# A change to a kernel

A Trainium2 kernel in raw Bass. Each change is traced through the code before it is run; then its result is given, and at the end why.

## The inputs

From the reference program:

~~~python
D_MODEL = 1024
BATCH = 1
SEQ = 512
DEPTH = 1
N_META = 16
HEAD_DIM = 64
FOX_HEADS = 8
FOX_WIDTH = FOX_HEADS * HEAD_DIM
RWKV_HEADS = 8
RWKV_WIDTH = RWKV_HEADS * HEAD_DIM
DECAY_LORA = 64
AAA_LORA = 64
GATE_LORA = 160
ATTN_BLOCK = 128
PEER_HEADS = 8
PEER_QDIM = 256
N_KEYS = 128
N_EXPERTS = N_KEYS * N_KEYS
PEER_TOPK = 16
PEER_CHUNK = 128
NORM_EPS = 1e-6
RWKV_GN_EPS = 64e-5
MASK_VALUE = -1e30
FOX_COLS = 3 * FOX_WIDTH + FOX_HEADS
RWKV_COLS = 3 * RWKV_WIDTH + DECAY_LORA + AAA_LORA + GATE_LORA
GATE_COLS = 2 * D_MODEL
IN_COLS = FOX_COLS + RWKV_COLS + GATE_COLS
kernel_name = 'fox_rwkv7_peer_hybrid_block'
_drawn_inputs = setup_inputs
def setup_inputs(seed: int = 0) -> dict:
    key = jax.random.key(seed)
    ks = iter(jax.random.split(key, 32))
    L = DEPTH
    def nrm(shape, scale):
        return scale * jax.random.normal(next(ks), shape, jnp.float32)
    def uni(shape, lo, hi):
        return jax.random.uniform(next(ks), shape, jnp.float32, lo, hi)
    return {
        'x': nrm((BATCH, SEQ, D_MODEL), 1.0),
        'meta_tokens': nrm((N_META, D_MODEL), 1.0),
        'norm1_g': 1.0 + nrm((L, D_MODEL), 0.02),
        'w_in': nrm((L, D_MODEL, IN_COLS), D_MODEL ** -0.5),
        'fox_q_norm': 1.0 + nrm((L, FOX_HEADS, HEAD_DIM), 0.02),
        'fox_k_norm': 1.0 + nrm((L, FOX_HEADS, HEAD_DIM), 0.02),
        'fox_f_bias': 4.0 + nrm((L, FOX_HEADS), 0.5),
        'rwkv_mu': uni((L, RWKV_COLS), 0.0, 1.0),
        'rwkv_w0': uni((L, RWKV_WIDTH), -6.0, -1.0),
        'rwkv_w_up': nrm((L, DECAY_LORA, RWKV_WIDTH), 0.1),
        'rwkv_a0': nrm((L, RWKV_WIDTH), 0.1),
        'rwkv_a_up': nrm((L, AAA_LORA, RWKV_WIDTH), 0.5 * AAA_LORA ** -0.5),
        'rwkv_g_up': nrm((L, GATE_LORA, RWKV_WIDTH), GATE_LORA ** -0.5),
        'rwkv_k_k': 0.85 + nrm((L, RWKV_WIDTH), 0.05),
        'rwkv_k_a': 1.0 + nrm((L, RWKV_WIDTH), 0.05),
        'rwkv_r_k': nrm((L, RWKV_HEADS, HEAD_DIM), 0.1),
        'rwkv_ln_g': 1.0 + nrm((L, RWKV_WIDTH), 0.02),
        'rwkv_ln_b': nrm((L, RWKV_WIDTH), 0.02),
        'w_branch_fox': nrm((L, FOX_WIDTH, D_MODEL), FOX_WIDTH ** -0.5),
        'w_branch_rwkv': nrm((L, RWKV_WIDTH, D_MODEL), RWKV_WIDTH ** -0.5),
        'w_out': nrm((L, D_MODEL, D_MODEL), D_MODEL ** -0.5),
        'norm2_g': 1.0 + nrm((L, D_MODEL), 0.02),
        'peer_w_q': nrm((L, D_MODEL, PEER_HEADS * PEER_QDIM), D_MODEL ** -0.5),
        'peer_sub_k1': nrm((L, N_KEYS, PEER_QDIM // 2), (PEER_QDIM // 2) ** -0.5),
        'peer_sub_k2': nrm((L, N_KEYS, PEER_QDIM // 2), (PEER_QDIM // 2) ** -0.5),
        'peer_u': nrm((L, N_EXPERTS, D_MODEL), D_MODEL ** -0.5),
        'peer_v': nrm((L, N_EXPERTS, D_MODEL), 0.5),
    }
def setup_inputs(seed=0):
    import zlib
    import numpy as np
    out = dict(_drawn_inputs(seed))
    spreads = {}
    factors = {'fox_q_norm': 5.257, 'fox_k_norm': 5.183, 'rwkv_ln_g': 2.832, 'rwkv_ln_b': 2.907}
    for name, (base, spread) in spreads.items():
        noise = np.random.default_rng([zlib.crc32(name.encode()), seed]).standard_normal(out[name].shape)
        drawn = base * np.exp(spread * noise) if base else spread * noise
        out[name] = __import__('jax').numpy.asarray(drawn.astype(out[name].dtype))
    for name, factor in factors.items():
        out[name] = (out[name] * factor).astype(out[name].dtype)
    return out
~~~

## The kernel

This version passes the check below. Parts that the changes do not touch are left out, as marked.

~~~python
from contextlib import ExitStack
import numpy as np
import concourse.bass as bass
from concourse import mybir
F32 = mybir.dt.float32
F32R = mybir.dt.float32r
BF16 = mybir.dt.bfloat16
U32 = mybir.dt.uint32
ALU = mybir.AluOpType
ACT = mybir.ActivationFunctionType
AX = mybir.AxisListType
P = 128
D = 1024
KD = D // P
N_META = 16
SEQ = 512
T = N_META + SEQ
# ... lines 18 to 22 left out
NQ = SEQ // P
# ... lines 24 to 39 left out
NCH = T // C
LEVELS = [2, 4, 8, 16, 32]
PH = 8
# ... lines 43 to 49 stand in the diff
    return nc.tensor.matmul(out, a[0], b[1], start=False, stop=stop)
def norm_and_project(nc, d, keep):
    cols, zT = keep["cols"], keep["zT"]
    with ExitStack() as ctx:
        def sb(name, shape, dt=F32):
            return ctx.enter_context(nc.sbuf_tensor(name, shape, dt))
        def sem(name):
            return ctx.enter_context(nc.semaphore(name))
# ... lines 58 to 63 left out
        wraw = sb("wraw", [P, 3, KD, P])
        wh = sb("wh", [P, 3, KD, P], F32R)
        wl = sb("wl", [P, 3, KD, P], F32R)
        ps = ctx.enter_context(nc.psum_tensor("ps_z", [P, 6, 512], F32))
        ps_ms = ctx.enter_context(nc.psum_tensor("ps_ms", [P, 2, 512], F32))
        loaded = sem("loaded")
        squared = sem("squared")
        summed = sem("summed")
        rooted = sem("rooted")
        rstd_ready = sem("rstd_ready")
        scaled = sem("scaled")
        x_hi = sem("x_hi")
        x_lo = sem("x_lo")
        w_in = [sem(f"w_arrived{s}") for s in range(3)]
        w_hi = sem("w_hi")
        w_lo = sem("w_lo")
# ... lines 80 to 82 left out
        def loop(eng, tile):
            for n in range(3):
                tile(n, n % 3)
            with eng.Fori(3, 39, 3) as n0:
# ... lines 87 to 90 left out
        def isn(n, k):
            return not isinstance(n, int) or n >= k
        block = ctx.enter_context(nc.Block())
        @block.sync
        def _(sp):
            sp.dma_start(hT[:], d["hT"]).then_inc(loaded, 16)
# ... lines 97 to 105 left out
        def _(act):
# ... lines 107 to 138 left out
        def _(dve):
# ... lines 140 to 168 left out
        def _(pe):
# ... lines 170 to 191 left out
    def __init__(self, eng, sem, base=0):
        self.eng, self.sem, self.base, self.n = eng, sem, base, 0
# ... lines 194 to 197 left out
def fox_attention(nc, d, keep):
# ... lines 199 to 205 left out
    with ExitStack() as ctx:
        def sb(name, shape, dt=F32):
            return ctx.enter_context(nc.sbuf_tensor(name, shape, dt))
        def sem(name):
            return ctx.enter_context(nc.semaphore(name))
# ... lines 211 to 226 left out
        s_ps = ctx.enter_context(nc.psum_tensor("s_ps", [P, 2, 1024], F32))
        pt_ps = ctx.enter_context(nc.psum_tensor("pt_ps", [P, 1024], F32))
        pv_ps = ctx.enter_context(nc.psum_tensor("pv_ps", [P, 512], F32))
        loaded = sem("f_loaded")
        logit = sem("f_logit")
        softplus = sem("f_softplus")
        steps = sem("f_dve_steps")
# ... lines 234 to 248 left out
        turned = sem("f_turned")
# ... lines 250 to 252 left out
        block = ctx.enter_context(nc.Block())
        @block.sync
        def _(sp):
            sp.dma_start(mask[:], d["mask"]).then_inc(loaded, 16)
            sp.dma_start(selall[:], d["sel"]).then_inc(loaded, 16)
        @block.scalar
        def _(act):
# ... lines 260 to 300 left out
        def _(dve):
# ... lines 302 to 336 left out
        def _(pe):
            pe.wait_ge(loaded, 32)
            pe.wait_ge(c_ready, 1)
            with pe.Fori(0, NP4) as it:
# ... lines 341 to 371 left out
                def turn(u):
                    i, b = UNITS[u][1], u % 2
                    pe.wait_ge(normed, it * NU + u + 1)
                    pe.wait_ge(pt_ready, it * 2 * NU + 2 * u)
                    for j in range(i + 1):
                        nc.tensor.transpose(pt_ps[:, j * P:j * P + P], pr[:, b, j * P:j * P + P], keep["ident"][:])
                    nc.tensor.transpose(pt_ps[0:16, 512:640], pr[:, b, (i + 1) * P:(i + 1) * P + 16],
                                        keep["ident"][:]).then_inc(turned, 1)
# ... lines 380 to 397 left out
def rwkv_inputs(nc, d, keep):
# ... lines 399 to 401 left out
    with ExitStack() as ctx:
        def sb(name, shape, dt=F32):
            return ctx.enter_context(nc.sbuf_tensor(name, shape, dt))
        def sem(name):
            return ctx.enter_context(nc.semaphore(name))
# ... lines 407 to 417 left out
        loaded = sem("r_loaded")
# ... lines 419 to 424 left out
        squared = sem("r_squared")
        summed = sem("r_summed")
        rooted = sem("r_rooted")
# ... lines 428 to 430 left out
        steps = sem("r_steps")
        block = ctx.enter_context(nc.Block())
        @block.sync
        def _(sp):
            sp.dma_start(wa_up[:], d["wa_up"]).then_inc(loaded, 16)
            sp.dma_start(g_up[:], d["g_up"]).then_inc(loaded, 16)
            sp.dma_start(reset[:], d["reset"]).then_inc(loaded, 16)
        @block.gpsimd
        def _(pool):
            def shift(i):
                z = zT[:, ZR + i]
                nc.gpsimd.tensor_tensor(diff[:, i, 0:1], keep["eps"][:, 3:4], z[:, 0:1], ALU.subtract).then_inc(diffed, 1)
                nc.gpsimd.tensor_tensor(diff[:, i, 1:T], z[:, 0:T - 1], z[:, 1:T], ALU.subtract).then_inc(diffed, 1)
            for i in range(12, NSH):
                shift(i)
            with pool.Fori(0, 12) as it:
                shift(it)
        @block.vector
        def _(dve):
# ... lines 450 to 483 left out
        def _(act):
# ... lines 485 to 502 left out
        def _(pe):
# ... lines 504 to 527 left out
def rwkv_recurrence(nc, d, keep):
    zT, L, Lx, kk, ka, yT = (keep[n] for n in ("zT", "L", "Lx", "kk", "ka", "yT"))
    NLEV = len(LEVELS)
    with ExitStack() as ctx:
        def sb(name, shape, dt=F32):
            return ctx.enter_context(nc.sbuf_tensor(name, shape, dt))
        def sem(name):
            return ctx.enter_context(nc.semaphore(name))
# ... lines 536 to 551 left out
        ps = ctx.enter_context(nc.psum_tensor("r_ps", [P, 8, 512], F32))
        loaded = sem("k_loaded")
        zeroed = sem("k_zeroed")
        exps = sem("k_exps")
        scaled = sem("k_scaled")
# ... lines 557 to 559 left out
        turned = sem("k_turned")
# ... lines 561 to 565 left out
        steps = sem("k_steps")
# ... lines 567 to 569 left out
        u_done = sem("k_u_done")
# ... lines 571 to 573 left out
        s_done = sem("k_s_done")
        s_add = sem("k_s_add")
        s_out = sem("k_s_out")
        block = ctx.enter_context(nc.Block())
        NSTEP = 4
        def order(eng, prepare, level, recur):
            def both(c, b):
                prepare(c, b)
                for lv in range(NLEV):
                    level(c, b, lv)
                    if not (isinstance(c, int) and c == 0):
                        recur(c - 1, 1 - b, lv)
# ... lines 586 to 591 left out
        def isn(c, k):
            return not isinstance(c, int) or c >= k
        @block.sync
        def _(sp):
            sp.dma_start(mgram[:], d["mgram"]).then_inc(loaded, 16)
            sp.dma_start(mlev[:], d["mlev"]).then_inc(loaded, 16)
            sp.dma_start(eye8[:], d["eye8"]).then_inc(loaded, 16)
        @block.scalar
        def _(act):
# ... lines 601 to 623 left out
        def _(dve):
# ... lines 625 to 680 left out
        def _(pe):
# ... lines 682 to 685 left out
            def head(h):
                return h // 2, slice(h % 2 * HD, h % 2 * HD + HD)
# ... lines 688 to 793 left out
def rwkv_output(nc, d, keep):
    cols, yT, bonus, g, yrT = (keep[n] for n in ("cols", "yT", "bonus", "g", "yrT"))
    X = slice(N_META, T)
    with ExitStack() as ctx:
        def sb(name, shape, dt=F32):
            return ctx.enter_context(nc.sbuf_tensor(name, shape, dt))
        def sem(name):
            return ctx.enter_context(nc.semaphore(name))
# ... lines 802 to 804 left out
        ps = ctx.enter_context(nc.psum_tensor("o_ps", [P, 8, 512], F32))
        mean, centred, squared, var, rooted, steps = (sem("o_" + n) for n in (
            "mean", "centred", "squared", "var", "rooted", "steps"))
        block = ctx.enter_context(nc.Block())
        @block.tensor
        def _(pe):
            for m in range(NP4):
                nc.tensor.matmul(ps[:, m], keep["blockmean"][:], yT[:, m, X], start=True, stop=True).then_inc(mean, 1)
            for m in range(NP4):
                pe.wait_ge(squared, m + 1)
                nc.tensor.matmul(ps[:, 4 + m], keep["blockmean"][:], sq[:, m], start=True, stop=True).then_inc(var, 1)
        @block.scalar
        def _(act):
            for m in range(NP4):
                act.wait_ge(centred, m + 1)
                nc.scalar.activation(sq[:, m], yc[:, m], ACT.Square).then_inc(squared, 1)
            for m in range(NP4):
                act.wait_ge(var, m + 1)
                nc.scalar.activation(rt[:, m], ps[:, 4 + m], ACT.Sqrt, bias=keep["eps"][:, 2:3]).then_inc(rooted, 1)
        @block.vector
        def _(dve):
# ... lines 826 to 838 left out
def branches_and_residual(nc, d, keep):
    cols, zT, yfT, yrT, acc = (keep[n] for n in ("cols", "zT", "yfT", "yrT", "acc"))
    X = slice(N_META, T)
    with ExitStack() as ctx:
        def sb(name, shape, dt=F32):
            return ctx.enter_context(nc.sbuf_tensor(name, shape, dt))
        def sem(name):
            return ctx.enter_context(nc.semaphore(name))
# ... lines 847 to 850 left out
        ps = ctx.enter_context(nc.psum_tensor("b_ps", [P, 8, 512], F32))
        loaded_b, loaded_o, x_loaded, gates, branch, parts, mixed_done, wout_done, h2_done = (sem("b_" + n) for n in (
            "loaded_b", "loaded_o", "x_loaded", "gates", "branch", "parts", "mixed", "wout", "h2"))
        block = ctx.enter_context(nc.Block())
        @block.sync
        def _(sp):
            sp.dma_start(wb[:], d["w_branch"]).then_inc(loaded_b, 16)
            sp.dma_start(wo[:], d["w_out"]).then_inc(loaded_o, 16)
            sp.dma_start(acc[:], d["x_tok"]).then_inc(x_loaded, 16)
        @block.scalar
        def _(act):
            for m in range(2 * KD):
                nc.scalar.activation(zT[:, ZGF + m, X], zT[:, ZGF + m, X], ACT.Sigmoid).then_inc(gates, 1)
        @block.tensor
        def _(pe):
# ... lines 866 to 887 left out
        def _(dve):
            for m in range(KD):
                for br in range(2):
# ... lines 891 to 894 left out
                    nc.vector.tensor_tensor(part[:, m % 2, br], ps[:, m % 2 * 2 + br], zT[:, ZGF + KD * br + m, X],
                                            ALU.mult).then_inc(parts, 1)
                dve.wait_ge(parts, 2 * m + 2)
                nc.vector.tensor_tensor(mixed[:, m], part[:, m % 2, 0], part[:, m % 2, 1], ALU.add).then_inc(mixed_done, 1)
            dve.wait_ge(x_loaded, 16)
            for n in range(2 * NQ):
                dve.wait_ge(wout_done, n + 1)
                o = acc[:, n // 2, n % 2 * 512:n % 2 * 512 + 512]
                nc.vector.tensor_tensor(o, ps[:, 4 + n % 4], o, ALU.add).then_inc(h2_done, 1)
def second_norm(nc, d, keep):
    cols, acc, x2h, x2l = (keep[n] for n in ("cols", "acc", "x2h", "x2l"))
    with ExitStack() as ctx:
        def sb(name, shape, dt=F32):
            return ctx.enter_context(nc.sbuf_tensor(name, shape, dt))
        def sem(name):
            return ctx.enter_context(nc.semaphore(name))
        sq = sb("n_sq", [P, 2, D])
        ms = sb("n_ms", [P, 2, NQ])
# ... lines 913 to 921 stand in the diff
                if i >= 2:
                    act.wait_ge(squared, i - 1)
                nc.scalar.activation(sq[:, i % 2], acc[:, i], ACT.Square, accum_out=ms[:, 0, i:i + 1]).then_inc(squared, 1)
            act.wait_ge(squared, NQ)
            nc.scalar.activation(ms[:, 1], ms[:, 0], ACT.Sqrt, bias=keep["eps"][:, 0:1], scale=1.0 / D).then_inc(rooted, 1)
            for k in range(KD):
                act.wait_ge(turned, k + 1)
                nc.scalar.activation(xT[:, k], ps[:, k], ACT.Copy, scale=cols[:, C_G2 + k:C_G2 + k + 1]).then_inc(gained, 1)
            for k in range(KD):
                act.wait_ge(gained, k + 1)
                nc.scalar.copy(x2h[:, k], xT[:, k]).then_inc(x_hi, 1)
        @block.vector
        def _(dve):
            dve.wait_ge(rooted, 1)
            nc.vector.reciprocal(ms[:, 0], ms[:, 1]).then_inc(inverted, 1)
            dve.wait_ge(inverted, 1)
            for i in range(NQ):
                nc.vector.tensor_scalar(xn[:, i], acc[:, i], ms[:, 0, i:i + 1], None, ALU.mult).then_inc(scaled, 1)
            for k in range(KD):
                dve.wait_ge(x_hi, k + 1)
                nc.vector.tensor_tensor(x2l[:, k], xT[:, k], x2h[:, k].bitcast(F32), ALU.subtract).then_inc(x_lo, 1)
        @block.tensor
        def _(pe):
            pe.wait_ge(scaled, NQ)
            for k in range(KD):
# ... lines 947 to 963 stand in the diff
        s = sb("s", [P, 2, NQ, NK])
        rest = sb("rest", [P, NQ, NK])
        top = sb("top", [P, 2, NQ, TOPK])
# ... lines 967 to 975 left out
        shifted = sb("shifted", [P, NQ, TOPK])
        gates = sb("gates", [P, NQ, TOPK])
        gsum = sb("gsum", [P, 2, NQ])
# ... lines 979 to 1029 stand in the diff
                        link(nc.vector.max(top[:, b, i, 0:8], s[:, b, i]))
                        link(nc.vector.match_replace(rest[:, i], top[:, b, i, 0:8], s[:, b, i], -3.0e38))
                        nc.vector.max_index(idx[:, b, i, 0:8], top[:, b, i, 0:8], s[:, b, i])
                        link(nc.vector.max(top[:, b, i, 8:16], rest[:, i]))
                        link(nc.vector.max_index(idx[:, b, i, 8:16], top[:, b, i, 8:16], rest[:, i]))
                    nc.vector.tensor_copy(idxf[:, b], idx[:, b]).then_inc(found, 1)
                    dve.wait_ge(found, h * 2 + b + 1)
                link(nc.vector.tensor_tensor(
                    cand[:].rearrange("p q (a b) -> p q a b", a=TOPK),
                    top[:, 0].unsqueeze(3).broadcast_to([P, NQ, TOPK, TOPK]),
                    top[:, 1].unsqueeze(2).broadcast_to([P, NQ, TOPK, TOPK]), ALU.add))
# ... lines 1041 to 1046 left out
                nc.vector.tensor_tensor(shifted[:], ctop[:], ctop[:, :, 0:1].broadcast_to([P, NQ, TOPK]),
                                        ALU.subtract).then_inc(shift_done, 1)
# ... lines 1049 to 1051 left out
                for j in range(2):
# ... lines 1053 to 1055 left out
                    link(nc.vector.tensor_tensor(eq[:], eq[:], idxf[:, j].unsqueeze(2).broadcast_to([P, NQ, TOPK, TOPK]),
                                                 ALU.mult))
                    link(nc.vector.reduce_sum(picks[:, j, :, h], eq[:], AX.X))
                dve.wait_ge(exp_done, h + 1)
                link(nc.vector.reduce_sum(gsum[:, 0], gates[:], AX.X))
                link(nc.vector.reciprocal(gsum[:, 1], gsum[:, 0]))
                nc.vector.tensor_tensor(picks[:, 2, :, h], gates[:],
                                        gsum[:, 1].unsqueeze(2).broadcast_to([P, NQ, TOPK]), ALU.mult).then_inc(listed, 1)
                dve.wait_ge(listed, h + 1)
# ... lines 1065 to 1118 stand in the diff
                    nc.vector.tensor_scalar(hot1[:, b, t], iota[:], picksT[:, 0, t1], picksT[:, 2, t1],
                                            ALU.is_equal, ALU.mult).then_inc(hot, 1)
                    nc.vector.tensor_scalar(hot2[:, b, t], iota[:], picksT[:, 1, t1], None,
                                            ALU.is_equal).then_inc(hot, 1)
            for n in range(2):
                step(n, n)
            with dve.Fori(2, NQ * NS - 1, 2) as n:
                for b in range(2):
# ... lines 1127 to 1156 stand in the diff
        def sb(name, shape, dt=F32):
# ... lines 1158 to 1181 stand in the diff
            group(1, 1)
            with eng.Fori(2, NG - 3, 2) as g:
                group(g, 0)
                group(g + 1, 1)
            group(NG - 2, 0)
# ... lines 1187 to 1295 stand in the diff
            return ctx.enter_context(nc.sbuf_tensor(name, shape, dt))
        keep = {}
        for name in CONSTS:
# ... lines 1299 to 1302 left out
        with nc.Block() as block:
            @block.gpsimd
            def _(pool):
# ... lines 1306 to 1311 stand in the diff
        norm_and_project(nc, d, keep)
        if stop == 1: return tap(nc, keep)
        fox_attention(nc, d, keep)
        if stop == 2: return tap(nc, keep)
        with ExitStack() as rwkv:
            for name in ("bonus", "g", "L", "Lx", "kk", "ka"):
                keep[name] = rwkv.enter_context(nc.sbuf_tensor("r_" + name, [P, NP4, T], F32, side="right"))
            rwkv_inputs(nc, d, keep)
            if stop == 3: return tap(nc, keep)
            keep["yT"] = keep["zT"][:, ZQ:ZQ + NP4]
            rwkv_recurrence(nc, d, keep)
            if stop == 4: return tap(nc, keep)
# ... lines 1324 to 1341 stand in the diff
def layout(x, meta_tokens, norm1_g, w_in, fox_q_norm, fox_k_norm, fox_f_bias,
           rwkv_mu, rwkv_w0, rwkv_w_up, rwkv_a0, rwkv_a_up, rwkv_g_up, rwkv_k_k,
           rwkv_k_a, rwkv_r_k, rwkv_ln_g, rwkv_ln_b, w_branch_fox, w_branch_rwkv,
# ... lines 1345 to 1351 left out
    d["x_tok"] = x.reshape(NQ, P, D).transpose(1, 0, 2)
    w = f(w_in)[0]
    fox, rwkv, gates = w[:, :1544], w[:, 1544:1544 + 1824], w[:, 3368:]
    pad = lambda n: z(D, n)
# ... lines 1356 to 1381 left out
    d["w_branch"] = wb.reshape(2, NP4, P, D).transpose(2, 0, 1, 3)
    d["w_out"] = f(w_out)[0].reshape(KD, P, D).transpose(1, 0, 2)
# ... lines 1384 to 1401 left out
~~~

## The check

Each version is built for the chip and then run in the instruction-level simulator with its race detector on. The run must end, and the outputs must be finite and agree with the reference within bounds. A version can fail by a data race, a semaphore race, a deadlock, NaN or inf, wrong values, a read of memory that it has not written, or a refusal by the build. The simulator fills memory that was never written with NaN and refuses most reads of bytes that still belong to an earlier tile.

## Change 1, to the kernel above

~~~diff
--- before.py
+++ after.py
@@ -43,7 +43,7 @@
 NK = 128
 TOPK = 16
 NCHUNK = 128
-GROUP = 2
+GROUP = 4
 def matmul3(nc, out, a, b, start, stop):
     nc.tensor.matmul(out, a[0], b[0], start=start, stop=False)
     nc.tensor.matmul(out, a[1], b[0], start=False, stop=False)
@@ -913,9 +913,13 @@
         xn = sb("n_xn", [P, NQ, D])
         xT = sb("n_xT", [P, KD, SEQ])
         ps = ctx.enter_context(nc.psum_tensor("n_ps", [P, 8, 512], F32))
-        squared, rooted, inverted, scaled, turned, gained, x_hi, x_lo = (sem("n_" + n) for n in (
-            "squared", "rooted", "inverted", "scaled", "turned", "gained", "x_hi", "x_lo"))
+        squared, rooted, inverted, scaled, turned, gained, x_hi, x_lo, stored = (sem("n_" + n) for n in (
+            "squared", "rooted", "inverted", "scaled", "turned", "gained", "x_hi", "x_lo", "stored"))
         block = ctx.enter_context(nc.Block())
+        @block.sync
+        def _(sp):
+            sp.dma_start(keep["H2"], acc[:]).then_inc(stored, 16)
+            sp.wait_ge(stored, 16)
         @block.scalar
         def _(act):
             for i in range(NQ):
@@ -947,17 +951,64 @@
                 for i in range(NQ):
                     mm = nc.tensor.transpose(ps[:, k, i * P:i * P + P], xn[:, i, k * P:k * P + P], keep["ident"][:])
                 mm.then_inc(turned, 1)
+def hidden_layer(nc, d, keep, sb, sem, count):
+    first = keep["first"]
+    x2h, x2l, HID = (keep[n] for n in ("x2h", "x2l", "HID"))
+    uraw = sb("uraw", [P, 2, KD, P])
+    uh = sb("uh", [P, 2, KD, P], F32R)
+    ul = sb("ul", [P, 2, KD, P], F32R)
+    hid = sb("hid", [P, 2, SEQ])
+    h_ps = keep["h_ps"]
+    u_in = [sem(f"u_arrived{s}") for s in range(2)]
+    stored = [sem(f"hid_stored{s}") for s in range(2)]
+    u_hi, u_lo, u_done, hid_out = (sem(n) for n in ("u_hi", "u_lo", "u_done", "hid_out"))
+    def isn(m, k):
+        return not isinstance(m, int) or m >= k
+    def rounds(m, s):
+        return (m // 2 + 1) * 16 if isinstance(m, int) else (m + (2 - s)) * 8
+    def load(sp, m, s):
+        if isn(m, 2):
+            sp.wait_ge(u_lo, m - 1)
+        sp.dma_start(uraw[:, s], d["u"][m + first]).then_inc(u_in[s], 16)
+    def store(sp, m, s):
+        sp.wait_ge(hid_out, m + 1)
+        sp.dma_start(HID[m + first], hid[:, s]).then_inc(stored[s], 16)
+    def split_hi(act, m, s):
+        act.wait_ge(u_in[s], rounds(m, s))
+        if isn(m, 2):
+            act.wait_ge(u_done, m - 1)
+        nc.scalar.copy(uh[:, s], uraw[:, s]).then_inc(u_hi, 1)
+    def gelu(act, m, s):
+        act.wait_ge(u_done, m + 1)
+        if isn(m, 2):
+            act.wait_ge(stored[s], rounds(m - 2, s))
+        nc.scalar.activation(hid[:, s], h_ps[:, s], ACT.Gelu).then_inc(hid_out, 1)
+    def split_lo(pool, m, s):
+        pool.wait_ge(u_hi, m + 1)
+        nc.gpsimd.tensor_tensor(ul[:, s], uraw[:, s], uh[:, s].bitcast(F32), ALU.subtract).then_inc(u_lo, 1)
+    def product(pe, m, s):
+        pe.wait_ge(u_lo, m + 1)
+        if isn(m, 2):
+            pe.wait_ge(hid_out, m - 1)
+        for k in range(KD):
+            mm = matmul3(nc, h_ps[:, s], (uh[:, s, k], ul[:, s, k]), (x2h[:, k], x2l[:, k]), k == 0, k == KD - 1)
+        mm.then_inc(u_done, 1)
+    def all_stored(sp):
+        for s in range(2):
+            sp.wait_ge(stored[s], count // 2 * 16)
+    return load, store, split_hi, gelu, split_lo, product, all_stored
 def peer_retrieval(nc, d, keep):
     x2h, x2l, picksT = (keep[n] for n in ("x2h", "x2l", "picksT"))
     NV = TOPK * TOPK
+    UPH = 12
     with ExitStack() as ctx:
         def sb(name, shape, dt=F32):
-            return ctx.enter_context(nc.sbuf_tensor(name, shape, dt))
+            return ctx.enter_context(nc.sbuf_tensor("q_" + name, shape, dt))
         def sem(name):
-            return ctx.enter_context(nc.semaphore(name))
-        wraw = sb("q_wraw", [P, 2, KD, P])
-        wh = sb("q_wh", [P, 2, KD, P], F32R)
-        wl = sb("q_wl", [P, 2, KD, P], F32R)
+            return ctx.enter_context(nc.semaphore("q_" + name))
+        wraw = sb("wraw", [P, 2, KD, P])
+        wh = sb("wh", [P, 2, KD, P], F32R)
+        wl = sb("wl", [P, 2, KD, P], F32R)
         subk = sb("subk", [P, 2, NK])
         iota = sb("iota16", [P, TOPK])
         qT = sb("qT", [P, 2, SEQ])
@@ -979,51 +1030,119 @@
         picks = sb("picks", [P, 3, NQ, PH, TOPK])
         q_ps = ctx.enter_context(nc.psum_tensor("q_ps", [P, 2, 512], F32))
         s_ps = ctx.enter_context(nc.psum_tensor("qs_ps", [P, 2, 512], F32))
-        t_ps = ctx.enter_context(nc.psum_tensor("qt_ps", [P, 3, 512], F32))
-        loaded = sem("q_loaded")
-        w_in = [sem(f"q_w_arrived{b}") for b in range(2)]
+        keep["h_ps"] = ctx.enter_context(nc.psum_tensor("qh_ps", [P, 2, 512], F32))
+        keep["first"] = 0
+        load, store, split_hi, gelu, split_lo, product, all_stored = hidden_layer(nc, d, keep, sb, sem, PH * UPH)
+        loaded = sem("loaded")
+        w_in = [sem(f"w_arrived{b}") for b in range(2)]
         w_hi, w_lo, q_done, q_out, s_done, s_out, found, shift_done, exp_done, listed, turned, t_out, steps = (
-            sem("q_" + n) for n in ("w_hi", "w_lo", "q_done", "q_out", "s_done", "s_out", "found", "shift_done",
-                                    "exp_done", "listed", "turned", "t_out", "steps"))
+            sem(n) for n in ("w_hi", "w_lo", "q_done", "q_out", "s_done", "s_out", "found", "shift_done",
+                             "exp_done", "listed", "turned", "t_out", "steps"))
         block = ctx.enter_context(nc.Block())
+        def heads(eng, head):
+            head(0)
+            with eng.Fori(1, PH - 1) as h:
+                head(h)
+            head(PH - 1)
+        def chunks(eng, h, a, b, step):
+            if isinstance(h, int) and h == 0 and a < 4:
+                for m in range(a, 4):
+                    step(m, m % 2)
+                a = 4
+            if a < b:
+                with eng.Fori(a, b - 1, 2) as j:
+                    for s in range(2):
+                        step(h * UPH + j + s, s)
         @block.sync
         def _(sp):
             sp.dma_start(subk[:], d["subk"]).then_inc(loaded, 16)
             sp.dma_start(iota[:], d["iota16"]).then_inc(loaded, 16)
-            for n in range(2):
-                sp.dma_start(wraw[:, n], d["w_q"][n]).then_inc(w_in[n], 16)
-            with sp.Fori(2, 2 * PH - 1, 2) as n:
-                for b in range(2):
-                    sp.wait_ge(w_lo, n + (b - 1))
-                    sp.dma_start(wraw[:, b], d["w_q"][n + b]).then_inc(w_in[b], 16)
+            for b in range(2):
+                sp.dma_start(wraw[:, b], d["w_q"][b]).then_inc(w_in[b], 16)
+            def both(m, s):
+                load(sp, m, s)
+                if not isinstance(m, int) or m >= 3:
+                    store(sp, m - 3, 1 - s)
+            def head(h):
+                chunks(sp, h, 0, 6, both)
+                if not isinstance(h, int) or h < PH - 1:
+                    for b in range(2):
+                        sp.wait_ge(w_lo, h * 2 + b + 1)
+                        sp.dma_start(wraw[:, b], d["w_q"][h * 2 + b + 2]).then_inc(w_in[b], 16)
+                chunks(sp, h, 6, UPH, both)
+            heads(sp, head)
+            for m in range(PH * UPH - 3, PH * UPH):
+                store(sp, m, m % 2)
+            all_stored(sp)
         @block.scalar
         def _(act):
-            act.wait_ge(loaded, 32)
-            with act.Fori(0, PH) as h:
-                for b in range(2):
-                    act.wait_ge(w_in[b], h * 16 + 16)
+            def split_w(h, b):
+                act.wait_ge(w_in[b], h * 16 + 16)
+                if not isinstance(h, int) or h > 0:
                     act.wait_ge(q_done, h * 2)
-                    nc.scalar.copy(wh[:, b], wraw[:, b]).then_inc(w_hi, 1)
+                nc.scalar.copy(wh[:, b], wraw[:, b]).then_inc(w_hi, 1)
+            def head(h):
                 for b in range(2):
                     act.wait_ge(q_done, h * 2 + b + 1)
-                    act.wait_ge(s_done, h * 2)
+                    if not isinstance(h, int) or h > 0:
+                        act.wait_ge(s_done, h * 2)
                     nc.scalar.copy(qT[:, b], q_ps[:, b]).then_inc(q_out, 1)
                 for b in range(2):
                     act.wait_ge(s_done, h * 2 + b + 1)
-                    act.wait_ge(found, h * 2)
+                    if not isinstance(h, int) or h > 0:
+                        act.wait_ge(found, h * 2)
                     nc.scalar.copy(s[:, b], s_ps[:, b]).then_inc(s_out, 1)
+                def step(m, sl):
+                    if not (isinstance(m, int) and m + 1 == PH * UPH):
+                        split_hi(act, m + 1, 1 - sl)
+                    if not isinstance(m, int) or m >= 1:
+                        gelu(act, m - 1, 1 - sl)
+                chunks(act, h, 0, 4, step)
+                if not isinstance(h, int) or h < PH - 1:
+                    for b in range(2):
+                        split_w(h + 1, b)
+                chunks(act, h, 4, 10, step)
                 act.wait_ge(shift_done, h + 1)
                 nc.scalar.activation(gates[:], shifted[:], ACT.Exp).then_inc(exp_done, 1)
-            for j in range(3):
-                act.wait_ge(turned, j + 1)
-                nc.scalar.copy(picksT[:, j], t_ps[:, j]).then_inc(t_out, 1)
+                if isinstance(h, int) and h == PH - 1:
+                    for m in range(h * UPH + 10, h * UPH + UPH):
+                        step(m, m % 2)
+                else:
+                    chunks(act, h, 10, UPH, step)
+            for b in range(2):
+                split_w(0, b)
+            split_hi(act, 0, 0)
+            heads(act, head)
+            gelu(act, PH * UPH - 1, 1)
+            act.wait_ge(turned, 3)
+            for j, bank in enumerate((q_ps[:, 0], q_ps[:, 1], s_ps[:, 0])):
+                nc.scalar.copy(picksT[:, j], bank).then_inc(t_out, 1)
+        @block.gpsimd
+        def _(pool):
+            def split_w(h, b):
+                pool.wait_ge(w_hi, h * 2 + b + 1)
+                nc.gpsimd.tensor_tensor(wl[:, b], wraw[:, b], wh[:, b].bitcast(F32), ALU.subtract).then_inc(w_lo, 1)
+            def head(h):
+                def step(m, sl):
+                    if not (isinstance(m, int) and m + 1 == PH * UPH):
+                        split_lo(pool, m + 1, 1 - sl)
+                chunks(pool, h, 0, 4, step)
+                if not isinstance(h, int) or h < PH - 1:
+                    for b in range(2):
+                        split_w(h + 1, b)
+                if isinstance(h, int) and h == PH - 1:
+                    for m in range(h * UPH + 4, h * UPH + UPH):
+                        step(m, m % 2)
+                else:
+                    chunks(pool, h, 4, UPH, step)
+            for b in range(2):
+                split_w(0, b)
+            split_lo(pool, 0, 0)
+            heads(pool, head)
         @block.vector
         def _(dve):
             link = Chain(dve, steps)
             for h in range(PH):
-                for b in range(2):
-                    dve.wait_ge(w_hi, h * 2 + b + 1)
-                    nc.vector.tensor_tensor(wl[:, b], wraw[:, b], wh[:, b].bitcast(F32), ALU.subtract).then_inc(w_lo, 1)
                 for b in range(2):
                     dve.wait_ge(s_out, h * 2 + b + 1)
                     for i in range(NQ):
@@ -1065,54 +1184,83 @@
         @block.tensor
         def _(pe):
             pe.wait_ge(loaded, 32)
-            with pe.Fori(0, PH) as h:
+            def head(h):
+                later = not isinstance(h, int) or h > 0
                 for b in range(2):
                     pe.wait_ge(w_lo, h * 2 + b + 1)
-                    pe.wait_ge(q_out, h * 2)
+                    if later:
+                        pe.wait_ge(q_out, h * 2)
                     for k in range(KD):
                         mm = matmul3(nc, q_ps[:, b], (wh[:, b, k], wl[:, b, k]), (x2h[:, k], x2l[:, k]), k == 0, k == KD - 1)
                     mm.then_inc(q_done, 1)
                 for b in range(2):
                     pe.wait_ge(q_out, h * 2 + b + 1)
-                    pe.wait_ge(s_out, h * 2)
+                    if later:
+                        pe.wait_ge(s_out, h * 2)
                     for i in range(NQ):
                         mm = nc.tensor.matmul(s_ps[:, b, i * NK:i * NK + NK], qT[:, b, i * P:i * P + P], subk[:, b],
                                               start=True, stop=True)
                     mm.then_inc(s_done, 1)
+                chunks(pe, h, 0, UPH, lambda m, sl: product(pe, m, sl))
+            heads(pe, head)
             pe.wait_ge(listed, PH)
-            for j in range(3):
+            for j, bank in enumerate((q_ps[:, 0], q_ps[:, 1], s_ps[:, 0])):
                 for i in range(NQ):
-                    mm = nc.tensor.transpose(t_ps[:, j, i * P:i * P + P],
+                    mm = nc.tensor.transpose(bank[:, i * P:i * P + P],
                                              picks[:, j, i].rearrange("p h k -> p (h k)"), keep["ident"][:])
                 mm.then_inc(turned, 1)
 def gate_matrix(nc, d, keep):
-    picksT = keep["picksT"]
+    picksT, G = keep["picksT"], keep["G"]
     TB = 4
     NS = P // TB
+    PER = 8
+    NT = NQ * NS // PER
+    COUNT = 2 * NT
     with ExitStack() as ctx:
         def sb(name, shape, dt=F32):
-            return ctx.enter_context(nc.sbuf_tensor(name, shape, dt))
+            return ctx.enter_context(nc.sbuf_tensor("g_" + name, shape, dt))
         def sem(name):
-            return ctx.enter_context(nc.semaphore(name))
+            return ctx.enter_context(nc.semaphore("g_" + name))
         iota = sb("iota128", [P, NK])
         hot1 = sb("hot1", [P, 2, TB, NK])
         hot2 = sb("hot2", [P, 2, TB, NK])
-        stage = sb("stage", [P, NK, P])
+        stage = sb("stage", [P, 2, NK, P])
         ps = ctx.enter_context(nc.psum_tensor("g_ps", [P, 2, TB, NK], F32))
-        loaded, hot, placed, staged, stored = (sem("g_" + n) for n in ("loaded", "hot", "placed", "staged", "stored"))
+        keep["h_ps"] = ctx.enter_context(nc.psum_tensor("gh_ps", [P, 2, 512], F32))
+        keep["first"] = NCHUNK - COUNT
+        load, store, split_hi, gelu, split_lo, product, all_stored = hidden_layer(nc, d, keep, sb, sem, COUNT)
+        loaded, hot, placed, staged = (sem(n) for n in ("loaded", "hot", "placed", "staged"))
+        g_stored = [sem(f"stage_stored{b}") for b in range(2)]
         block = ctx.enter_context(nc.Block())
+        def turns(eng, turn):
+            turn(0)
+            turn(1)
+            with eng.Fori(2, NT - 1) as t:
+                turn(t)
+            turn(NT - 1)
         @block.sync
         def _(sp):
             sp.dma_start(iota[:], d["iota128"]).then_inc(loaded, 16)
-            for i in range(NQ):
-                sp.wait_ge(staged, NS * (i + 1))
-                sp.dma_start(keep["G"][:, :, i * P:i * P + P].rearrange("a b t -> b a t"), stage[:]).then_inc(stored, 16)
-            sp.wait_ge(stored, 16 * NQ)
+            def turn(t):
+                for s in range(2):
+                    load(sp, 2 * t + s, s)
+                    if not isinstance(t, int) or t >= 2:
+                        store(sp, 2 * t + s - 3, 1 - s)
+            turns(sp, turn)
+            for m in range(COUNT - 3, COUNT):
+                store(sp, m, m % 2)
+            all_stored(sp)
+        @block.gpsimd
+        def _(pool):
+            def turn(t):
+                for s in range(2):
+                    split_lo(pool, 2 * t + s, s)
+            turns(pool, turn)
         @block.vector
         def _(dve):
             dve.wait_ge(loaded, 16)
             def step(n, b):
-                if not isinstance(n, int):
+                if not isinstance(n, int) or n >= 2:
                     dve.wait_ge(placed, n - 1)
                 for t in range(TB):
                     t1 = bass.ds(n * TB + t, 1)
@@ -1127,30 +1275,51 @@
                     step(n + b, b)
         @block.tensor
         def _(pe):
-            def step(n, b):
-                pe.wait_ge(hot, (n + 1) * 2 * TB)
-                if not isinstance(n, int):
-                    pe.wait_ge(staged, n - 1)
-                for t in range(TB):
-                    mm = nc.tensor.matmul(ps[:, b, t], hot2[:, b, t], hot1[:, b, t], start=True, stop=True)
-                mm.then_inc(placed, 1)
-            for n in range(2):
-                step(n, n)
-            with pe.Fori(2, NQ * NS - 1, 2) as n:
-                for b in range(2):
-                    step(n + b, b)
+            def turn(t):
+                for s in range(2):
+                    product(pe, 2 * t + s, s)
+                    for i in range(PER // 2):
+                        n, b = t * PER + s * (PER // 2) + i, i % 2
+                        pe.wait_ge(hot, (n + 1) * 2 * TB)
+                        if not isinstance(n, int) or n >= 2:
+                            pe.wait_ge(staged, n - 1)
+                        for j in range(TB):
+                            mm = nc.tensor.matmul(ps[:, b, j], hot2[:, b, j], hot1[:, b, j], start=True, stop=True)
+                        mm.then_inc(placed, 1)
+            turns(pe, turn)
         @block.scalar
         def _(act):
-            for i in range(NQ):
-                if i:
-                    act.wait_ge(stored, 16 * i)
-                with act.Fori(0, NS - 1, 2) as n:
-                    for b in range(2):
-                        act.wait_ge(placed, n + (i * NS + b + 1))
-                        nc.scalar.copy(stage[:, :, bass.ds((n + b) * TB, TB)].rearrange("p a t -> p t a"),
+            def turn(t, tile, r):
+                for s in range(2):
+                    m = 2 * t + s
+                    if not (isinstance(t, int) and m + 1 >= COUNT):
+                        split_hi(act, m + 1, 1 - s)
+                    if not (isinstance(t, int) and m == 0):
+                        gelu(act, m - 1, 1 - s)
+                    for i in range(PER // 2):
+                        n, b = s * (PER // 2) + i, i % 2
+                        act.wait_ge(placed, t * PER + n + 1)
+                        nc.scalar.copy(stage[:, tile % 2, :, bass.ds((r * PER + n) * TB, TB)].rearrange("p a t -> p t a"),
                                        ps[:, b]).then_inc(staged, 1)
+            split_hi(act, 0, 0)
+            for tile in range(NQ):
+                t0 = tile * NT // NQ
+                if tile >= 2:
+                    act.wait_ge(g_stored[tile % 2], 16 * (tile // 2))
+                turn(t0, tile, 0)
+                if tile == 0:
+                    turn(1, tile, 1)
+                with act.Fori(2 if tile == 0 else 1, 3) as r:
+                    turn(t0 + r, tile, r)
+                turn(t0 + 3, tile, 3)
+                act.wait_ge(staged, NS * (tile + 1))
+                act.dma_start(G[:, :, tile * P:tile * P + P].rearrange("a b t -> b a t"),
+                              stage[:, tile % 2]).then_inc(g_stored[tile % 2], 16)
+            gelu(act, COUNT - 1, 1)
+            for b in range(2):
+                act.wait_ge(g_stored[b], 32)
 def experts(nc, d, keep):
-    x2h, x2l, acc, G = (keep[n] for n in ("x2h", "x2l", "acc", "G"))
+    acc, G, HID = (keep[n] for n in ("acc", "G", "HID"))
     NG = NCHUNK // GROUP
     NB = 2 * NQ
     with ExitStack() as ctx:
@@ -1158,24 +1327,18 @@
             return ctx.enter_context(nc.sbuf_tensor(name, shape, dt))
         def sem(name):
             return ctx.enter_context(nc.semaphore(name))
-        uraw = sb("uraw", [P, GROUP, KD, P])
-        uh = sb("uh", [P, GROUP, KD, P], F32R)
-        ul = sb("ul", [P, GROUP, KD, P], F32R)
         vraw = sb("vraw", [P, GROUP, D])
         vh = sb("vh", [P, 2, GROUP, D], F32R)
         vl = sb("vl", [P, 2, GROUP, D], F32R)
         gm = sb("gm", [P, GROUP, SEQ])
-        hid = sb("hid", [P, GROUP, SEQ])
-        wt = sb("wt", [P, GROUP, SEQ])
+        hid = sb("e_hid", [P, GROUP, SEQ])
         wh = sb("e_wh", [P, 2, GROUP, SEQ], F32R)
         wl = sb("e_wl", [P, 2, GROUP, SEQ], F32R)
-        h_ps = ctx.enter_context(nc.psum_tensor("h_ps", [P, GROUP, 512], F32))
-        o_ps = ctx.enter_context(nc.psum_tensor("eo_ps", [P, 4, 512], F32))
-        u_in = [sem(f"e_u_arrived{s}") for s in range(GROUP)]
+        o_ps = ctx.enter_context(nc.psum_tensor("eo_ps", [P, 8, 512], F32))
         v_in = [sem(f"e_v_arrived{s}") for s in range(GROUP)]
         g_in = [sem(f"e_g_arrived{s}") for s in range(GROUP)]
-        u_hi, u_lo, v_hi, v_lo, u_done, hid_out, w_done, w_hi, w_lo, v_done, added, stored = (sem("e_" + n) for n in (
-            "u_hi", "u_lo", "v_hi", "v_lo", "u_done", "hid_out", "w_done", "w_hi", "w_lo", "v_done", "added", "stored"))
+        acc_in, v_hi, v_lo, w_done, w_hi, w_lo, v_done, added, stored = (sem("e_" + n) for n in (
+            "acc_in", "v_hi", "v_lo", "w_done", "w_hi", "w_lo", "v_done", "added", "stored"))
         block = ctx.enter_context(nc.Block())
         def groups(eng, group):
             group(0, 0)
@@ -1187,109 +1350,76 @@
             group(NG - 1, 1)
         def isn(g, k):
             return not isinstance(g, int) or g >= k
-        def more(g):
-            return not isinstance(g, int) or g + 1 < NG
         @block.sync
         def _(sp):
+            sp.dma_start(acc[:], keep["H2"]).then_inc(acc_in, 16)
             def group(g, b):
                 for s in range(GROUP):
                     n = g * GROUP + s
                     if isn(g, 1):
-                        sp.wait_ge(u_lo, (g - 1) * GROUP + s + 1)
-                    sp.dma_start(uraw[:, s], d["u"][n]).then_inc(u_in[s], 16)
-                    if isn(g, 1):
                         sp.wait_ge(v_lo, (g - 1) * GROUP + s + 1)
-                        sp.wait_ge(w_done, (g - 1) * GROUP + s + 1)
+                        sp.wait_ge(w_lo, (g - 1) * GROUP + s + 1)
                     sp.dma_start(vraw[:, s], d["v"][n]).then_inc(v_in[s], 16)
                     sp.dma_start(gm[:, s], G[n]).then_inc(g_in[s], 16)
+                    sp.dma_start(hid[:, s], HID[n]).then_inc(g_in[s], 16)
             groups(sp, group)
             sp.wait_ge(added, NG * NB)
             sp.dma_start(d["out"].rearrange("(i p) n -> p i n", p=P), acc[:]).then_inc(stored, 16)
             sp.wait_ge(stored, 16)
         @block.scalar
         def _(act):
-            def split_u(g, s):
-                act.wait_ge(u_in[s], (g + 1) * 16)
-                if isn(g, 1):
-                    act.wait_ge(u_done, (g - 1) * GROUP + s + 1)
-                nc.scalar.copy(uh[:, s], uraw[:, s]).then_inc(u_hi, 1)
             def group(g, b):
                 for s in range(GROUP):
+                    n = g * GROUP + s
                     act.wait_ge(v_in[s], (g + 1) * 16)
                     if isn(g, 2):
                         act.wait_ge(v_done, (g - 1) * NB)
                     nc.scalar.copy(vh[:, b, s], vraw[:, s]).then_inc(v_hi, 1)
+                    act.wait_ge(w_done, n + 1)
+                    nc.scalar.copy(wh[:, b, s], hid[:, s]).then_inc(w_hi, 1)
+            groups(act, group)
+        @block.gpsimd
+        def _(pool):
+            def group(g, b):
                 for s in range(GROUP):
-                    n = g * GROUP + s
-                    act.wait_ge(u_done, n + 1)
-                    if isn(g, 1):
-                        act.wait_ge(w_done, n - GROUP + 1)
-                    nc.scalar.activation(hid[:, s], h_ps[:, s], ACT.Gelu).then_inc(hid_out, 1)
-                    act.wait_ge(w_done, n + 1)
-                    nc.scalar.copy(wh[:, b, s], wt[:, s]).then_inc(w_hi, 1)
-                if more(g):
-                    for s in range(GROUP):
-                        split_u(g + 1, s)
-            for s in range(GROUP):
-                split_u(0, s)
-            groups(act, group)
+                    pool.wait_ge(v_hi, g * GROUP + s + 1)
+                    nc.gpsimd.tensor_tensor(vl[:, b, s], vraw[:, s], vh[:, b, s].bitcast(F32), ALU.subtract).then_inc(v_lo, 1)
+            groups(pool, group)
         @block.vector
         def _(dve):
             def add(g, o):
                 dve.wait_ge(v_done, g * NB + o + 1)
                 a = acc[:, o // 2, o % 2 * 512:o % 2 * 512 + 512]
-                nc.vector.tensor_tensor(a, o_ps[:, o % 4], a, ALU.add).then_inc(added, 1)
-            def split_u(g, s):
-                dve.wait_ge(u_hi, g * GROUP + s + 1)
-                nc.vector.tensor_tensor(ul[:, s], uraw[:, s], uh[:, s].bitcast(F32), ALU.subtract).then_inc(u_lo, 1)
+                nc.vector.tensor_tensor(a, o_ps[:, o], a, ALU.add).then_inc(added, 1)
             def group(g, b):
                 for s in range(GROUP):
-                    dve.wait_ge(v_hi, g * GROUP + s + 1)
-                    nc.vector.tensor_tensor(vl[:, b, s], vraw[:, s], vh[:, b, s].bitcast(F32), ALU.subtract).then_inc(v_lo, 1)
-                for s in range(GROUP):
                     n = g * GROUP + s
-                    dve.wait_ge(hid_out, n + 1)
-                    dve.wait_ge(g_in[s], (g + 1) * 16)
-                    nc.vector.tensor_tensor(wt[:, s], hid[:, s], gm[:, s], ALU.mult).then_inc(w_done, 1)
+                    dve.wait_ge(g_in[s], (g + 1) * 32)
+                    nc.vector.tensor_tensor(hid[:, s], hid[:, s], gm[:, s], ALU.mult).then_inc(w_done, 1)
                     dve.wait_ge(w_hi, n + 1)
-                    nc.vector.tensor_tensor(wl[:, b, s], wt[:, s], wh[:, b, s].bitcast(F32), ALU.subtract).then_inc(w_lo, 1)
-                for o in range(NB):
+                    nc.vector.tensor_tensor(wl[:, b, s], hid[:, s], wh[:, b, s].bitcast(F32), ALU.subtract).then_inc(w_lo, 1)
                     if isn(g, 1):
-                        add(g - 1, o)
-                    if o % 3 == 1 and o // 3 < GROUP and more(g):
-                        split_u(g + 1, o // 3)
-            for s in range(GROUP):
-                split_u(0, s)
+                        for o in range(s * NB // GROUP, (s + 1) * NB // GROUP):
+                            add(g - 1, o)
+            dve.wait_ge(acc_in, 16)
             groups(dve, group)
             for o in range(NB):
                 add(NG - 1, o)
         @block.tensor
         def _(pe):
-            def vs(g, b):
+            def group(g, b):
                 pe.wait_ge(w_lo, (g + 1) * GROUP)
                 pe.wait_ge(v_lo, (g + 1) * GROUP)
                 for o in range(NB):
                     i, half = o // 2, o % 2
-                    if isn(g, 1) or o >= 4:
-                        pe.wait_ge(added, g * NB + (o - 3))
+                    if isn(g, 1):
+                        pe.wait_ge(added, (g - 1) * NB + (o + 1))
                     for s in range(GROUP):
-                        mm = matmul3(nc, o_ps[:, o % 4], (wh[:, b, s, i * P:i * P + P], wl[:, b, s, i * P:i * P + P]),
+                        mm = matmul3(nc, o_ps[:, o], (wh[:, b, s, i * P:i * P + P], wl[:, b, s, i * P:i * P + P]),
                                      (vh[:, b, s, half * 512:half * 512 + 512], vl[:, b, s, half * 512:half * 512 + 512]),
                                      s == 0, s == GROUP - 1)
                     mm.then_inc(v_done, 1)
-            def group(g, b):
-                for s in range(GROUP):
-                    n = g * GROUP + s
-                    pe.wait_ge(u_lo, n + 1)
-                    if isn(g, 1):
-                        pe.wait_ge(hid_out, n - GROUP + 1)
-                    for k in range(KD):
-                        mm = matmul3(nc, h_ps[:, s], (uh[:, s, k], ul[:, s, k]), (x2h[:, k], x2l[:, k]), k == 0, k == KD - 1)
-                    mm.then_inc(u_done, 1)
-                if isn(g, 1):
-                    vs(g - 1, 1 - b)
             groups(pe, group)
-            vs(NG - 1, 1)
 def build(nc, d, stop=99, tap=None):
     with ExitStack() as ctx:
         def sb(name, shape, dt=F32):
@@ -1306,6 +1436,8 @@
                 for i, e in enumerate(EPS_COLS):
                     nc.gpsimd.memset(keep["eps"][:, i:i + 1], e)
         keep["G"] = nc.dram_tensor("G_scratch", (NK, NK, SEQ), F32, kind="Internal").ap()
+        keep["HID"] = nc.dram_tensor("HID_scratch", (NCHUNK, P, SEQ), F32, kind="Internal").ap()
+        keep["H2"] = nc.dram_tensor("H2_scratch", (P, NQ, D), F32, kind="Internal").ap()
         early = ctx.enter_context(ExitStack())
         keep["zT"] = early.enter_context(nc.sbuf_tensor("zT", [P, NZ, T], F32, side="right"))
         keep["yfT"] = early.enter_context(nc.sbuf_tensor("yfT", [P, NP4, SEQ], F32, side="right"))
@@ -1324,18 +1456,20 @@
             keep["yrT"] = keep["zT"][:, ZK:ZK + NP4, 0:SEQ]
             rwkv_output(nc, d, keep)
             if stop == 5: return tap(nc, keep)
-        keep["acc"] = sb("acc", [P, NQ, D])
+        keep["acc"] = early.enter_context(nc.sbuf_tensor("acc", [P, NQ, D], F32, side="right"))
         branches_and_residual(nc, d, keep)
         if stop == 6: return tap(nc, keep)
-        early.close()
-        keep["x2h"] = sb("x2h", [P, KD, SEQ], F32R)
-        keep["x2l"] = sb("x2l", [P, KD, SEQ], F32R)
-        keep["picksT"] = sb("picksT", [P, 3, SEQ])
-        second_norm(nc, d, keep)
-        peer_retrieval(nc, d, keep)
-        if stop == 7: return tap(nc, keep)
-        gate_matrix(nc, d, keep)
-        if stop == 8: return tap(nc, keep)
+        with ExitStack() as mid:
+            keep["picksT"] = mid.enter_context(nc.sbuf_tensor("picksT", [P, 3, SEQ], F32))
+            for name in ("x2h", "x2l"):
+                keep[name] = mid.enter_context(nc.sbuf_tensor(name, [P, KD, SEQ], F32R))
+            second_norm(nc, d, keep)
+            early.close()
+            peer_retrieval(nc, d, keep)
+            if stop == 7: return tap(nc, keep)
+            gate_matrix(nc, d, keep)
+            if stop == 8: return tap(nc, keep)
+        keep["acc"] = sb("acc2", [P, NQ, D])
         experts(nc, d, keep)
 def _columns(vectors):
     return np.concatenate([v.reshape(-1, P).T for v in vectors], axis=1)
~~~

### Trace

1. Hunks in order.
- `GROUP = 4`: four chunks per group in `experts`.
- `second_norm`: semaphore `stored`, and a DMA of `acc` to `H2`.
- `hidden_layer`: two slots each of `uraw`, `uh`, `ul`, `hid`; two `h_ps` banks; semaphores `u_in[s]`, `stored[s]`, `u_hi`, `u_lo`, `u_done`, `hid_out`.
- `peer_retrieval`: names gain `q_`; `t_ps` goes; 96 chunks are interleaved; the weight split moves to GpSimd.
- `gate_matrix`: `stage` doubled, 32 more chunks, G stores on the scalar queue.
- `experts`: hidden work removed, `HID` loaded, eight `o_ps` banks.
- `build`: DRAM scratches, `acc` on the right, `mid` stack, `acc2`.

2. `second_norm`. `sp.dma_start(keep["H2"], acc[:])` copies `[P, NQ, D]` to the same shape. `acc` was written in the previous block and is only read here; `sp.wait_ge(stored, 16)` keeps the DMA inside the block, and `early.close()` comes after it. Nothing reuses those bytes too early.

3. Space in `gate_matrix`, in bytes per partition: `picksT` 6144, `x2h` and `x2l` 32768, `iota` 512, `hot1` and `hot2` 8192, `stage` 131072, three u tiles 24576, `hid` 4096. The sum is 207360. The Trainium skill's SBUF page gives about 208 KiB usable, so about 5,500 remain for the constants. Their sizes are in left-out lines; `ident` and `blockmean` would take 512 each as 128-wide fp32 tiles. The total cannot be completed, and nothing printed exceeds it. `experts` needs 16 KiB for `acc2` and 128 KiB of its own. PSUM is 6 banks in `peer_retrieval`, 4 in `gate_matrix`, 8 in `experts`.

4. `hidden_layer` slots. `rounds(m, s)` for a register m = s + 2j is (2j + 2) * 8 = 16(j + 1), equal to the integer form. `load` of m waits `u_lo` at m-1, so chunk m-2 has been split by both engines before `uraw[:, s]` is overwritten. `split_hi` waits `u_done` at m-1 before it overwrites `uh`. `split_lo` follows `u_hi`, so the old `ul` has been consumed. `product` waits `hid_out` at m-1 before it reuses its PSUM bank. `gelu` waits `stored[s]` at `rounds(m - 2, s)`, so it depends on `store(m - 2)` having been issued without waiting for `gelu(m)`. That dependency must be checked in both callers.

5. First caller, `peer_retrieval`. `both` does `load(m)`, then `store(m - 3)` for m >= 3. Head 0 runs m = 0..3 as integers: m = 3 issues `store(0)`, m = 4 `store(1)`, m = 5 `store(2)`. The scalar engine in step 3 does `split_hi(4)`, then `gelu(2)`, which needs `stored[0]` at 16. `store(0)` needs only `hid_out` at 1, given by `gelu(0)` in step 1, so this proceeds. `load(4)` follows `store(0)` and needs `u_lo` at 3, from chunk 2.

6. Do the weight loads block that caller? After chunks 0..5 the sync queue waits `w_lo` at 1 and 2, produced by GpSimd before `split_lo(0)`. The last of those six trips needs `u_lo` at 4 and `hid_out` at 3, both reached by scalar steps 0..3. Then `split_w(1, b)` waits `w_in[b]` at 32 and is served. At the head boundary, scalar step 11 calls `split_hi(12)`; `load(12)` needs `u_lo` at 11, from `split_lo(10)`, while `store(8)` before it needs `gelu(8)` of step 9. The last trips are 94 and 95, then `gelu(95)`; tail stores 93, 94, 95 complete 48 per slot, matching `count // 2 * 16` = 768.

7. Was anything lost with the removed scalar `wait_ge(loaded, 32)`? `iota` is read by VectorE. The tensor engine still waits `loaded` at 32, and `s_done`, `s_out` carry that order to VectorE. The final transposes reuse `q_ps` and `s_ps[:, 0]`: the tensor engine waited `q_out` to 16, and `listed` at 8 follows VectorE's wait on `s_out` at 16. The old contents have been read out.

8. GpSimd operands: `wraw`, `wh`, `wl` and the u tiles are all in SBUF, so the PSUM ban is not touched. The Trainium skill does not say whether GpSimd may write this 32-bit F32R form; no printed refusal follows.

9. Second caller, `gate_matrix`. COUNT = 32, NT = 16, so `first` = 96. The sync queue runs:
`load(sp, 2 * t + s, s)`
`if not isinstance(t, int) or t >= 2: store(sp, 2 * t + s - 3, 1 - s)`
Turn 0 gives `load(0)`, `load(1)`. Turn 1 gives `load(2)`, `load(3)`, with no store. Turn 2 gives `load(4)`, `store(1, 1)`, `load(5)`, `store(2, 0)`. Turn 15 stores 27 and 28; the tail stores 29, 30, 31. Which trip stores chunk 0? It would be 2t + s = 3, that is t = 1, s = 1, which the guard `t >= 2` excludes. `store(0)` is never issued.

10. Consequence on the scalar engine. In `turn(1, 0, 1)`, s = 1, m = 3: `split_hi(4)` needs `load(4)`, which turn 2 issues once `u_lo` reaches 3, and that happens. Next is `gelu(act, 2, 0)`. `isn(2, 2)` holds, so it waits `stored[0]` at `rounds(0, 0)` = 16. `stored[0]` is a new semaphore of this block. Its first increment would come from `store(2, 0)`, whose first line is `sp.wait_ge(hid_out, 3)`. `hid_out` has received `gelu(0)` and `gelu(1)` only, so it is 2; the third increment is `gelu(2)` itself. The sync queue waits for the scalar engine and the scalar engine for the sync queue.

11. Can another line break the cycle? The G stores increment `g_stored`, a different pair. Every even store is behind `store(2, 0)` on the in-order sync queue. Even without the cycle, 15 even chunks give 240, while `all_stored` asks 256.

12. `experts`, briefly. Each `g_in[s]` collects 32 from two DMAs per trip, and `(g + 1) * 32` requires both. Those loads for the next trip wait `w_lo`, after `hid` and `gm` were read. `added` at `(g - 1) * NB + o + 1` frees bank o. No fault is found here, and this stage is not reached.

13. Ranking. Space is tight but unproved; no race was found before `gate_matrix`. The missing `store(0)` blocks on every schedule at turn 1 of `gate_matrix`. The forecast is a deadlock between `gelu(2)` and `store(2)`.

Verdict before the run: it deadlocks (chance of passing: 3 in 100).

### Result

The version deadlocked.

~~~text
DeadlockException: Deadlock detected!
simulate(): machine quiescent with 27 timeline(s) still parked — deadlock:
  core 0 I-6312: parked on SemWait { wait: SyncWait { sync_type: semaphore, id: 229, ant_name: Some("g_u_hi"), wait_mode: sem_ge_reg, wait_value: None, wait_reg: Some("Pool_tmp_6309") }, receive_overhead_ns: 35 }
  core 0 I-6699: parked on SemWait { wait: SyncWait { sync_type: semaphore, id: 236, ant_name: Some("g_staged"), wait_mode: sem_ge_imm, wait_value: Some(13), wait_reg: None }, receive_overhead_ns: 29 }
  core 0 I-7021: parked on SemWait { wait: SyncWait { sync_type: semaphore, id: 227, ant_name: Some("g_hid_stored0"), wait_mode: sem_ge_imm, wait_value: Some(16), wait_reg: None }, receive_overhead_ns: 8 }
[cut]
~~~

## Trying a fix

Steps 9 to 11 already found this fault. Scalar is parked on `g_hid_stored0` at 16, which is `gelu(2)`; `g_staged` at 13 is the tensor engine at n = 14 and `g_u_hi` is GpSimd, both downstream. The printed message is cut. `store(0)` must be issued before `store(2)`, with guard 2t + s >= 3.

~~~diff
--- before.py
+++ after.py
@@ -1245,5 +1245,5 @@
                 for s in range(2):
                     load(sp, 2 * t + s, s)
-                    if not isinstance(t, int) or t >= 2:
+                    if not isinstance(t, int) or 2 * t + s >= 3:
                         store(sp, 2 * t + s - 3, 1 - s)
             turns(sp, turn)
~~~

Turn 1 now issues `store(0, 0)` after `load(3)`. It needs only `hid_out` at 1, which `gelu(0)` gives, so `stored[0]` reaches 16 before `gelu(2)` needs it. Each slot then gets 16 stores, 256 in all, as `all_stored` asks. No memory or semaphore is added. What remains is `experts`, which has not yet run: a race, a wrong value or a bound there could still show. Its printed waits and counts close, so a pass is likely. Chance of passing: 88 in 100.

The patched version passed the check.

The run confirms that with chunk 0 stored the kernel ends with right outputs, in the simulator only and not on a chip. `experts`, the open risk of the forecast, passed too. It was not all that remained: the failing run had stopped in turn 1 of `gate_matrix`, so most of that stage had not run either, and it passed as well. The patch cures the fault and gives up nothing of the change: the one added store fills a missing index. The forecast's "256 in all" is the count of each slot, 16 stores of 16; the two slots together receive 512.

## Why change 1 failed

The rule comes from the code: a wait needs an increment that does not depend on that wait, so a delayed step must be issued for its first index too. Before the change no such store existed: `hid` stayed on chip inside `experts`, where the Gelu activation waited for `u_done` and, from the second group on, `w_done`, and for no store. A chip would hang too (not run): the Trainium skill's page on debugging hangs lists unsatisfiable semaphore waits as a cause.

The trace in hindsight. The forecast was right. Steps 9 and 10 decided it. Recounted: turn 15 stores 27 and 28, 15 even chunks give 240 against 256, and the `gate_matrix` sum is 207360 bytes with about 5,500 left. Step 3 rested on left-out constants, and step 8 left open whether Pool may write the F32R tiles. The failing run got past the build and into `gate_matrix`, which settles space and the acceptance of these Pool instructions there. The patched version, which differs only in the guard, clears `experts` in the simulator.

To carry over. When a loop of chunks is split into turns and a delayed step carries a guard, check for each index of the delayed step, the first above all, that some trip issues it. A guard on the turn number alone can drop an index that a guard on the chunk number would keep.
